# A change to a kernel

A Trainium2 kernel in raw Bass. Each change is traced through the code before it is run; then its result is given, and at the end why.

## The inputs

From the reference program:

~~~python
D_MODEL = 1024
BATCH = 1
SEQ = 512
DEPTH = 1
CHUNK = 128
RET_HEADS = 4
RET_DK = 128
RET_DV = 256
RET_QK_W = RET_HEADS * RET_DK
RET_V_W = RET_HEADS * RET_DV
SGU_GROUPS = 4
SGU_W = 1024
SGU_GW = SGU_W // SGU_GROUPS
D_FF = 2816
CONV_W = 3
ROPE_BASE = 10000.0
EPS = 1e-6
IN_SPLITS = (RET_QK_W, RET_QK_W, RET_V_W, RET_V_W, SGU_W, SGU_W, D_MODEL, D_MODEL)
IN_W = sum(IN_SPLITS)
HEAD_DIM = 64
A_HEADS = 8
A_KV_HEADS = 2
IDX_HEADS = 8
IDX_DIM = 64
TOPK_MAX = 256
B_HEADS = 8
B_KV_HEADS = 2
WINDOW = 128
Q_BLOCK = 128
D_FF_2 = 4 * D_MODEL
ROPE_THETA = 10000.0
RMS_EPS = 1e-6
LN_EPS = 1e-6
A_Q = A_HEADS * HEAD_DIM
A_KV = A_KV_HEADS * HEAD_DIM
IDX_Q = IDX_HEADS * IDX_DIM
B_Q = B_HEADS * HEAD_DIM
B_KV = B_KV_HEADS * HEAD_DIM
SPLIT_SIZES = (A_Q, A_KV, A_KV, IDX_Q, IDX_DIM, IDX_HEADS, B_Q, B_KV, B_KV, D_MODEL, D_MODEL)
D_IN = sum(SPLIT_SIZES)
_drawn_inputs = setup_inputs
def setup_inputs(seed=0):
    out = dict(first_inputs(seed))
    for name, value in second_inputs(seed + 1).items():
        if name != "x":
            out[name + "_2"] = value
    return out
def setup_inputs(seed=0):
    import zlib
    import numpy as np
    out = dict(_drawn_inputs(seed))
    spreads = {}
    factors = {'sgu_ln_b': 3.733,
     'b_spatial': 4.121,
     'conv_b': 3.042,
     'attn_norm_w_2': 8.0,
     'idx_k_norm_w_2': 8.0,
     'idx_k_norm_b_2': 8.0,
     'sinks_2': 41.012,
     'mlp_norm_w_2': 4.093,
     'final_norm_w_2': 8.05}
    for name, (base, spread) in spreads.items():
        noise = np.random.default_rng([zlib.crc32(name.encode()), seed]).standard_normal(out[name].shape)
        drawn = base * np.exp(spread * noise) if base else spread * noise
        out[name] = __import__('jax').numpy.asarray(drawn.astype(out[name].dtype))
    for name, factor in factors.items():
        out[name] = (out[name] * factor).astype(out[name].dtype)
    return out
~~~

## The kernel

This version passes the check below. Parts that the changes do not touch are left out, as marked.

~~~python
import concourse.bass as bass
from concourse import mybir
from contextlib import ExitStack
P = 128
D = 1024
S = 512
NT = S // P
KT = D // P
RET_H, RET_DK, RET_DV = 4, 128, 256
SGU_G = 4
FF = 2816
FB = FF // P
FF2 = 4096
HD = 64
HEADS, KV_HEADS = 8, 2
TOPK = min(256, S // 4)
EPS = 1e-6
NEG = -1.0e30
LOWEST = -3.0e38
STRIP = (2 * NT - 1) * P
IN1_G = 2 * RET_H * RET_DK + RET_H * RET_DV
IN1_U = IN1_G + RET_H * RET_DV
# ... lines 23 to 31 left out
IB_W = IN2_BQ - IN2_IQ2
PAIRS = 2 * NT * HEADS
TILE = [0, 1, 2, 3, 3, 2, 1, 0]
HEAD = [0, 4, 1, 5, 2, 6, 3, 7]
GA_IN = 7
GA_PARTS = 4 * (KT - GA_IN)
PARTS = [2 + 4 * n for n in range(GA_PARTS)] + [23 + n * 11 // 13 for n in range(13)] + [34, 34, 35]
A_T_AT = [2, 3, 4, 5, 6]
def part_of(n):
    if n < GA_PARTS:
        return 0, GA_IN + n // 4, n % 4, 4
    n -= GA_PARTS
    return 1, n // 2, n % 2, 2
def pair(kind, p):
    return [(kind, 2 * p), (kind, 2 * p + 1)] if 0 <= p < PAIRS // 2 else []
# ... lines 47 to 63 left out
def in_order(rank):
    return [e for step in ATTENTION for e in sorted(step, key=rank)]
def later(kind, ranks):
    steps = [[] for _ in range(len(ATTENTION) + 1)]
    for p, step in enumerate(ATTENTION):
        for e in sorted(step, key=lambda e: ranks[p % 2].get(e[0], 4)):
            steps[p + (e[0] == kind)].append(e)
    return [e for p, step in enumerate(steps)
            for e in sorted(step, key=lambda e: 3 if e[0] == kind else ranks[p % 2].get(e[0], 4))]
def has_ticket(kind, n):
    if kind == "part":
        return part_of(n)[2] == part_of(n)[3] - 1
    return kind not in ("values", "sums", "o_split")
ATTENTION = attention_steps()
EVENTS = [e for step in ATTENTION for e in step]
ACT_EVENTS = in_order(lambda e: {"logits": 0, "probs_T": 1, "out_T": 2, "o_split": 4}.get(e[0], 3))
DVE_EVENTS = later("out_T", {0: {"logits": 0, "probs_T": 1, "sums": 2}, 1: {"probs_T": 0, "sums": 1, "logits": 2}})
TICKETED = [e for e in EVENTS if has_ticket(*e)]
RETENTION = [("scores", 0), ("scores", 1), ("values", 0), ("scores", 2), ("values", 1),
             ("scores", 3), ("values", 2), ("values", 3)]
TICKETS = [("h1", 8), ("qkvg", 8), ("conv_cols", 1), ("spatial_T", 1), ("vg", 12), ("qk_T", 8), ("g_end", 4), ("ret", 24), ("sv", 8),
# ... lines 85 to 90 left out
UNITS = [("qkvg", 12), ("sv", 4), ("u", 4), ("a_ret", 4), ("y_ret", 4), ("a_sgu", 4), ("y_sgu", 4),
# ... lines 92 to 94 left out
def starts(parts):
    at, out = 0, {}
    for name, n in parts:
        out[name] = at
        at += n
    return out, at
T0, N_TICKETS = starts(TICKETS)
ROTATING, COLUMN_BANK, VALUES_BANK = 5, 5, 6
PROBS_B, PROBS_A = 8, 8
LATE_COLUMNS = ((1, KT - 2), (1, KT - 1))
def banks():
    out, rotating = [], 0
    for t in range(N_TICKETS):
        n = t - T0["attention"]
        if not 0 <= n < len(TICKETED):
            out.append(t % 8)
        elif TICKETED[n][0] == "part" and part_of(TICKETED[n][1])[:2] not in LATE_COLUMNS:
            out.append(COLUMN_BANK)
        else:
            out.append(rotating % ROTATING)
            rotating += 1
    return out
BANK = banks()
TURN = [BANK[:t].count(BANK[t]) for t in range(N_TICKETS)]
U0, N_UNITS = starts(UNITS)
UNIT = 2048
GIVEN = [0, *range(U0["out1"], N_UNITS)]
JOINT = {phase: U0[phase] + n - 2 for phase, n in (("out1", 4), ("down1", FB // 2), ("out2", 4))}
NEXT = {"out1": "up1", "down1": "kv_iq", "out2": "up2"}
def slot_tables():
    slot, free = {u: u % 2 for u in range(N_UNITS)}, {u: u for u in range(N_UNITS)}
    for phase, u in JOINT.items():
        slot[u], slot[u + 1] = (phase, 0), u % 2
        free[u], free[u + 1] = u - 1, u
        if phase in NEXT:
            slot[u + 2], slot[u + 3] = (u + 1) % 2, (phase, 1)
            free[u + 2], free[u + 3], free[u + 4] = u + 1, u + 1, u + 3
    return slot, free
SLOT, FREE = slot_tables()
def raw_count(u):
    return 32 * (u // 2 + u % 2)
def hi_count(u):
    return sum((v in GIVEN) == (u in GIVEN) for v in range(u + 1))
def event(kind, n):
    return T0["attention"] + TICKETED.index((kind, n))
def column_ticket(which, c):
    return event("part", next(n for n in range(len(PARTS)) if part_of(n)[:2] == (which, c) and has_ticket("part", n)))
B_KV = [T0["b_kv_0"], T0["b_kv_0"] + 1, T0["b_kv_1"], T0["b_kv_1"] + 1]
G_B = [T0["g_b_0"], T0["g_b_1"], T0["g_b_2"]] + [T0["g_b_3"] + n for n in range(5)]
G_A = [T0["g_a"] + c for c in range(GA_IN)] + [column_ticket(0, c) for c in range(GA_IN, KT)]
Y_B = [column_ticket(1, c) for c in range(KT)]
OTB_AT = 40
HI_AT = {1: U0["y_b"], GA_PARTS + 1: U0["y_b"] + 1, GA_PARTS + 9: U0["y_a"]}
def completion_order():
    order = list(range(N_TICKETS))
    for phase, h in (("out1", "h2"), ("down1", "h3"), ("out2", "h4")):
        o, h, k = T0[phase], T0[h], T0["kv_iq"]
        after = [o, o + 1, o + 2, o + 3, o + 4, h, h + 1, o + 5, o + 6, h + 2, h + 3, o + 7]
        if phase == "down1":
            after += [k, h + 4, h + 5, k + 1, h + 6, h + 7, k + 2, k + 3]
        for n, t in enumerate(after):
            order[t] = o + n
    return order
ORDER = completion_order()
FF2_Q = FF2 // 1024
PRODUCTS = ("A11 B11", "A12 B21", "S1 T1", "S2 T2", "S4 B22", "S3 T3", "A22 T4")
LOADS = ("B11", "B21", "B12", "B22")
CHAIN = {0: "a", 1: "b", 2: "c", 3: "a", 4: "c", 5: "a", 6: "a"}
OPENS = (0, 1, 2)
TO_X = ((0, 0), (0, 0), (2, 1), (0, 1), (0, 1), (2, 1), (2, 0))
VECTOR_LOW = (2, 3, 5, 6)
BETWEEN = (("up", 0), ("down", 0), ("down", 1), ("up", 1), ("down", 2), ("down", 3), ("up", 2), ("down", 4), ("down", 5),
           ("up", 3), ("down", 6))
def second_mlp():
    up = [[("up", q, j) for j in range(4)] for q in range(FF2_Q)]
    down = [[("down", q, n) for n in range(7)] for q in range(FF2_Q)]
    out = up[0][2:]
    for q in range(FF2_Q - 1):
        out += [up[q + 1][n] if kind == "up" else down[q][n] for kind, n in BETWEEN]
    return out + down[FF2_Q - 1]
STREAM = second_mlp()
AT = {step: v for v, step in enumerate(STREAM)}
RAW_SLOTS, W_SLOTS, A_SLOTS = 5, 3, 3
def low_count(v):
    by_vector = [kind == "down" and n in VECTOR_LOW for kind, _, n in STREAM]
    return by_vector[v], by_vector[:v + 1].count(by_vector[v])
def raw_places():
    free = [(None, s) for s in range(RAW_SLOTS)]
    place, turn, after, used = {}, {}, {}, [0] * RAW_SLOTS
    for v, (kind, q, j) in enumerate(STREAM):
        names = [j] if kind == "up" else LOADS if j == 0 else ()
        for name in names:
            freed, s = free.pop(0)
            used[s] += 1
            place[kind, q, name], turn[kind, q, name], after[kind, q, name] = s, used[s], freed
        if kind == "up":
            free.append((v, place[kind, q, j]))
        elif j >= 3:
            free.append((v, place[kind, q, {3: "B11", 4: "B22", 5: "B12", 6: "B21"}[j]]))
    return place, turn, after
PLACE, RAW_TURN, RAW_AFTER = raw_places()
HELD = {"B11": "B11", "B21": "B21", "B12": "B12", "B22": "B22", "T1": "B11", "T2": "B11", "T3": "B12", "T4": "B21"}
ADDS = ("T1", "T2", "T3", "T4")
TOKEN_SUMS = ("S3", "S1", "S2", "S4")
def tail_banks():
    out = []
    for kind, q, j in STREAM:
        for k in range(2):
            if kind == "up":
                out.append((2 + 2 * (j % 2) if q == 0 else 2 if j == 0 else 6 * (q % 2)) + k)
            else:
                out.append({"a": 6 * (q % 2), "b": 2, "c": 4}[CHAIN[j]] + k)
    return out
TAIL_BANK = tail_banks()
class Count:
    def __init__(self, engine, sem):
        self.engine, self.sem, self.n = engine, sem, 0
    def up(self, instruction):
        instruction.then_inc(self.sem, 1)
        self.n += 1
    def wait(self):
        if self.n:
            self.engine.wait_ge(self.sem, self.n)
    def take(self, n=1):
        self.n += n
        self.engine.wait_ge(self.sem, self.n)
def two_blocks(nc: bass.Bass, a, out: bass.AP):
    f32 = mybir.dt.float32
    f32r = mybir.dt.float32r
    ALU = mybir.AluOpType
    ACT = mybir.ActivationFunctionType
    ctx = ExitStack()
    with ctx:
        BASE = (nc.sbuf_base + 31) // 32 * 32
        KB = 1024
        def at(name, shape, offset, dt=f32):
            return nc.alloc_sbuf_tensor_at(name, shape, dt, offset=int(BASE + offset))
# ... lines 232 to 247 left out
        A = small0 + 3776 + 832
# ... lines 249 to 343 left out
        spare = {(phase, n): [at(f"{part}_{phase}_{n}", [P, UNIT], A + k * KB, f32r)
                              for part, k in zip(("spare_hi", "spare_lo"), pair)]
                 for phase, pairs in spare_at.items() for n, pair in enumerate(pairs)}
        def tail_raw_of(v):
            kind, q, j = STREAM[v]
            name = j if kind == "up" else HELD[PRODUCTS[j].split()[1]]
            return tail_raw[PLACE[kind, q, name]]
        def tail_slot(v):
            s = U0["up2"] % 2
            return [(w_hi[:, s, :], w_lo[:, s, :]), (tail_hi3[:, :], tail_lo3[:, :]),
                    (w_hi[:, 1 - s, :], w_lo[:, 1 - s, :])][v % W_SLOTS]
        def tokens_of(q, name):
            if name == "S3":
                return s3[:, :, :]
            k, t = {"A11": (0, 0), "S2": (0, 0), "A12": (1, 0), "S4": (1, 0), "A21": (0, 1), "S1": (0, 1),
                    "A22": (1, 1)}[name]
            return f2[q % 2][:, 4 * k:4 * k + 4, t * S // 2:(t + 1) * S // 2]
        def probs_of(s):
            return probs_b[:, s % PROBS_B, :] if s < NT * HEADS else probs_a[:, s % PROBS_A, :]
        def slot_of(u):
            s = SLOT[u]
            return (w_hi[:, s, :], w_lo[:, s, :]) if s in (0, 1) else [tile[:, :] for tile in spare[s]]
        ps = ctx.enter_context(nc.psum_tensor("ps", [P, 8, S], f32))
        def sem(name):
            return ctx.enter_context(nc.semaphore(name))
# ... lines 369 to 413 left out
        gated = sem("gated")
        f_hi_made = sem("f_hi_made")
        f_made = sem("f_made")
        ik_stats = sem("ik_stats")
        ik_rms = sem("ik_rms")
        i_rotated = sem("i_rotated")
        b_rotated = sem("b_rotated")
        a_rotated = sem("a_rotated")
        probs_made = sem("probs_made")
        sigmoids_made = sem("sigmoids_made")
        sinks_arg = sem("sinks_arg")
        sinks_exp = sem("sinks_exp")
        ri_made = sem("ri_made")
        o_made = sem("o_made")
        oTa_made = sem("oTa_made")
        values_made = [sem(f"values_made{g}") for g in range(KV_HEADS)]
        tail_loaded = [sem(f"tail_loaded{s}") for s in range(RAW_SLOTS)]
        tail_hi = sem("tail_hi")
        tail_low = [sem("tail_low_pool"), sem("tail_low_dve")]
        tail_started = sem("tail_started")
        tail_ready = sem("tail_ready")
        tail_taken = sem("tail_taken")
        weights_added = sem("weights_added")
        tokens_added = sem("tokens_added")
        squared = sem("squared")
        a_hi_made = sem("a_hi_made")
        a_lo_made = sem("a_lo_made")
        out_made = sem("out_made")
        stored = sem("stored")
        def bank(t):
            return ps[:, BANK[t], :]
        def await_psum(engine, t, i=0):
            engine.wait_ge(psum_ready, i * 8 + (ORDER[t] + 1))
        def await_evacuated(engine, t, i=0):
            engine.wait_ge(evacuated[BANK[t]], i + (TURN[t] + 1))
        def await_loaded(engine, kind, q, name):
            engine.wait_ge(tail_loaded[PLACE[kind, q, name]], 32 * RAW_TURN[kind, q, name])
        def await_low(engine, v):
            by_vector, n = low_count(v)
            engine.wait_ge(tail_low[by_vector], n)
        block = ctx.enter_context(nc.Block())
        @block.sync
        def _(sp):
            def load(u, src, k, i=0, per=0):
                if u >= 2 or per:
                    sp.wait_ge(unit_split, i * (2 * per) + 2 * (u - 1))
                if len(src.shape) == 4:
                    dst = raw[:, u % 2, :].rearrange("p (k h n) -> p k h n", k=k, h=2)
                    parts = [(dst[:, :, h, :], src[:, :, h, :]) for h in range(2)]
                else:
                    dst = raw[:, u % 2, 0:k * src.shape[2]].rearrange("p (k n) -> p k n", k=k)
                    parts = [(dst[:, h:h + k // 2, :], src[:, h:h + k // 2, :]) for h in (0, k // 2)]
                for h, (part, of) in enumerate(parts):
                    sp.dma_start(part, of).then_inc(raw_loaded[u % 2] if u or per else first_loaded[h], 16)
            def load_heads(u, src):
                sp.wait_ge(unit_split, 2 * (u - 1))
                dst = raw[:, u % 2, :].rearrange("p (k n) -> p k n", k=4)
                for g in range(KV_HEADS):
                    of = src[g * 4 * HD:(g + 1) * 4 * HD, :].rearrange("(k p) n -> p k n", p=HD)
                    sp.dma_start(dst[g * HD:(g + 1) * HD, :, :], of).then_inc(raw_loaded[u % 2], 16)
            def load_x(t):
                sp.dma_start(x[:, t, :], a["x"][0, t * P:(t + 1) * P, :]).then_inc(x_loaded[t], 16)
            load_x(0)
            load_x(1)
            def rows(name):
                return a[name].rearrange("(k p) n -> p k n", p=P)
            def wide(name, c, n=512):
                w = rows(name)
                return [w[:, h * 4:h * 4 + 4, c:c + n] for h in range(2)]
# ... lines 483 to 507 left out
            def narrow(phase, name, c, n=4):
                for j in range(n):
                    load(U0[phase] + j, rows(name)[:, :, c + j * 256:c + j * 256 + 256], KT)
# ... lines 511 to 515 left out
            def long(phase, name, n, row0=0):
                w = rows(name)
                with sp.Fori(0, n // 2) as i:
                    for j in range(2):
                        load(U0[phase] + j, w[:, bass.ds(i * 4 + (row0 + 2 * j), 2), :], 2, i, 2)
                if n % 2:
                    load(U0[phase] + n - 1, w[:, row0 + 2 * n - 2:row0 + 2 * n, :], 2)
# ... lines 523 to 529 left out
            def load_wide2(phase, c, n=512):
                for h, src in enumerate(wide("w_in2", c, n)):
                    load(U0[phase] + h, src, 4)
# ... lines 533 to 580 left out
        def _(pool):
            def split(u, i=0, n=UNIT):
                s = u % 2
                hi, lo = slot_of(u)
                given = u in GIVEN
                if not given:
                    pool.wait_ge(raw_loaded[s], i * 32 + raw_count(u))
                    if u >= 2:
                        pool.wait_ge(unit_started, i * 2 + FREE[u])
                    nc.gpsimd.tensor_tensor(hi[:, 0:n], raw[:, s, 0:n], zero.broadcast_to([P, n]),
                                            ALU.add).then_inc(unit_hi, 1)
                pool.wait_ge(hi_given if given else unit_hi, i * 2 + hi_count(u))
                for half in range(2):
                    c = slice(half * n // 2, (half + 1) * n // 2)
                    nc.gpsimd.tensor_tensor(lo[:, c], raw[:, s, c], hi[:, c].bitcast(f32),
                                            ALU.subtract).then_inc(unit_split, 1)
            def split_all(u, end):
                if u % 2:
                    split(u)
                    u += 1
                with pool.Fori(0, (end - u) // 2) as i:
                    for s in range(2):
                        split(u + s, i)
                if (end - u) % 2:
                    split(end - 1)
            nc.gpsimd.memset(zero, 0.0).then_inc(zero_set, 1)
            pool.wait_ge(zero_set, 1)
            pool.wait_ge(hi_given, 1)
            pool.wait_ge(unit_split, 1)
            half = slice(UNIT // 2, UNIT)
            nc.gpsimd.tensor_tensor(w_lo[:, 0, half], raw[:, 0, half], w_hi[:, 0, half].bitcast(f32),
                                    ALU.subtract).then_inc(unit_split, 1)
            split(1)
            split_all(2, U0["out1"])
            for u in range(U0["out1"], U0["up1"]):
                split(u)
            split_all(U0["up1"] + 2, JOINT["down1"])
            for u in range(JOINT["down1"], U0["kv_iq"]):
                split(u)
            split_all(U0["g_b"] + 2, U0["out2"])
            for u in range(U0["out2"], U0["up2"]):
                split(u)
            for v in range(len(STREAM)):
                if low_count(v)[0]:
                    continue
                hi, lo = tail_slot(v)
                pool.wait_ge(tail_hi, v + 1)
                nc.gpsimd.tensor_tensor(lo[:, 0:UNIT // 2], tail_raw_of(v)[:, 0:UNIT // 2],
                                        hi[:, 0:UNIT // 2].bitcast(f32), ALU.subtract)
                nc.gpsimd.tensor_tensor(lo[:, UNIT // 2:UNIT], tail_raw_of(v)[:, UNIT // 2:UNIT],
                                        hi[:, UNIT // 2:UNIT].bitcast(f32), ALU.subtract).then_inc(tail_low[0], 1)
        @block.tensor
        def _(pe):
            h_in = Count(pe, h_made)
            def claim(t, i=0):
                if TURN[t]:
                    pe.wait_ge(evacuated[BANK[t]], i + TURN[t])
            def three(dst, a_hi, a_lo, b_hi, b_lo, start, stop, onto=False):
                first = nc.tensor.matmul(dst, a_hi, b_hi, start=start, stop=False, skip_group_check=onto)
                nc.tensor.matmul(dst, a_hi, b_lo, start=False, stop=False, skip_group_check=onto)
                return first, nc.tensor.matmul(dst, a_lo, b_hi, start=False, stop=stop, skip_group_check=onto)
            def weights(u, k, n, i=0, per=0, wait=True):
                if wait:
                    pe.wait_ge(unit_split, i * (2 * per) + 2 * (u + 1))
                pair = slot_of(u + per)
                return [w[:, 0:k * n].rearrange("p (k n) -> p k n", k=k) for w in pair]
# ... lines 647 to 665 left out
            def column(u, t, k, n, c, r_hi, r_lo, i=0, per=0, ready=None):
                hi, lo = weights(u, k, n, i, per, wait=c == 0)
                claim(t, i)
                for kk in range(k):
                    if ready:
                        ready(kk)
                    cc = slice(c * P, (c + 1) * P)
                    first, last = three(bank(t), hi[:, kk, cc], lo[:, kk, cc], r_hi[:, kk, :],
                                        r_lo[:, kk, :], kk == 0, kk == k - 1)
                    if c == 0 and kk == 0:
                        first.then_inc(unit_started, 1)
                last.then_inc(psum_ready, 1)
            def unit_T(u, t, k, n, r_hi, r_lo, i=0, per=0, ready=None):
                for c in range(n // P):
                    column(u, t + c, k, n, c, r_hi, r_lo, i, per, None if c else ready)
            def h1_transposes(tt, half):
                h_in.take()
                transposes(T0["h1"] + 4 * half + tt, [h_rows[:, 4 * half + n, tt * P:(tt + 1) * P] for n in range(4)])
# ... lines 684 to 758 left out
            def long(phase, n, l_hi, l_lo, ready, after=None):
                for j in range(n - 2):
                    unit_L(U0[phase] + j, T0[phase], 2 * j, l_hi, l_lo, j == 0, False, ready)
                if phase in JOINT:
                    last_two_L(U0[phase] + n - 2, T0[phase], 2 * n - 4, l_hi, l_lo, ready, after)
                else:
                    for j in range(n - 2, n):
                        unit_L(U0[phase] + j, T0[phase], 2 * j, l_hi, l_lo, False, j == n - 1, ready)
            def transposes(t, blocks, width=P):
                claim(t)
                for n, src in enumerate(blocks):
                    k = src.shape[0]
                    last = nc.tensor.transpose(ps[:, BANK[t], n * width:n * width + width], src, ident[0:k, 0:k])
                last.then_inc(psum_ready, 1)
            def h_transposes(phase, tt):
                h_in.take()
                for half in range(2):
                    transposes(T0[phase] + 2 * tt + half,
                               [h_rows[:, 4 * half + n, tt * P:(tt + 1) * P] for n in range(4)])
            def warm(t, n):
                for _ in range(n):
                    nc.tensor.matmul(bank(t), idle[:, 0:P], idle[:, P:P + S], start=True, stop=True)
            def await_h(phase, tt):
                for half in range(2):
                    await_evacuated(pe, T0[phase] + 2 * tt + half)
            def narrow(phase, r_hi, r_lo, ready=None):
                for j in range(4):
                    unit_T(U0[phase] + j, T0[phase] + 2 * j, KT, 256, r_hi, r_lo, ready=ready if j == 0 else None)
            def wide(phase, n=512):
                for h in range(2):
                    unit_N(U0[phase] + h, T0[phase], 4, n, 4 * h, h == 0, h == 1)
            def table_transposes():
                pe.wait_ge(tables_loaded, 16 * 9)
                transposes(T0["conv_cols"], [conv_rows[:, n, :] for n in range(4)], 2 * FB)
                transposes(T0["spatial_T"], [spatial[:, g, :] for g in range(SGU_G)])
# ... lines 794 to 874 left out
            def head_pairs(src, tt, t):
                transposes(t, [src[:, tt, r * P:(r + 1) * P] for r in range(4)])
            def await_tickets(base, n):
                for t in range(base, base + n):
                    await_evacuated(pe, t)
            def index_scores(tt):
                n = (tt + 1) * P
                for h in range(HEADS):
                    t = T0[f"index{tt}"] + h
                    claim(t)
                    r = slice(HD * (h % 2), HD * (h % 2) + HD)
                    nc.tensor.matmul(ps[:, BANK[t], 0:n], qT_a[r, h // 2, tt * P:(tt + 1) * P], kT_a[r, 0:n],
                                     start=True, stop=True).then_inc(psum_ready, 1)
            def gb_column(c):
                column(U0["g_b"] + c // 2, G_B[c], KT, 256, c % 2, hT_hi, hT_lo)
# ... lines 890 to 950 left out
            def swa_value(kb, g):
                return bkv[:, kb, P + g * HD:P + (g + 1) * HD]
            def dsa_value(kb, g):
                return kn[:, kb, P + g * HD:P + (g + 1) * HD]
# ... lines 955 to 1013 left out
            def claim_tail(e):
                b = TAIL_BANK[e]
                if b in TAIL_BANK[:e]:
                    pe.wait_ge(tail_taken, max(n for n in range(e) if TAIL_BANK[n] == b) + 1)
                else:
                    pe.wait_ge(evacuated[b], BANK.count(b))
                return ps[:, b, :]
            def up2_unit(v):
                hi, lo = [w.rearrange("p (k n) -> p k n", k=KT) for w in tail_slot(v)]
                await_low(pe, v)
                for c in range(2):
                    dst = claim_tail(2 * v + c)
                    cc = slice(c * P, (c + 1) * P)
                    for kk in range(KT):
                        first, last = three(dst, hi[:, kk, cc], lo[:, kk, cc], hT_hi[:, kk, :], hT_lo[:, kk, :],
                                            kk == 0, kk == KT - 1)
                        if c == 0 and kk == 0:
                            first.then_inc(tail_started, 1)
                    last.then_inc(tail_ready, 1)
# ... lines 1033 to 1051 left out
        FIRST_ACT = [("square", 0), ("square", 1), ("high", 0), ("hT", 0, 0), ("high", 1), ("high", 2), ("square", 2),
                     ("hT", 1, 0), ("square", 3), ("hT", 2, 0), ("hT", 3, 0)] + [("hT", tt, 1) for tt in range(NT)]
        FIRST_DVE = [("rows", 0, 0), ("low", 0), ("hT", 0, 0), ("low", 1), ("rows", 1, 0), ("rows", 2, 0), ("hT", 1, 0),
                     ("rows", 3, 0), ("hT", 2, 0), ("rows", 0, 1), ("hT", 3, 0), ("rows", 1, 1), ("hT", 0, 1),
                     ("rows", 2, 1), ("hT", 1, 1), ("rows", 3, 1), ("hT", 2, 1), ("hT", 3, 1)]
        STEPS = [("A", 0), ("B", 0), ("A", 1), ("C", 0), ("B", 1), ("A", 2), ("C", 1), ("B", 2),
                 ("A", 3), ("C", 2), ("B", 3), ("C", 3)]
        @block.scalar
        def _(act):
# ... lines 1061 to 1065 left out
            def evacuate(t, dst, func, src=None):
                await_psum(act, t)
                nc.scalar.activation(dst, bank(t) if src is None else src, func).then_inc(evacuated[BANK[t]], 1)
            def give_hi(u, i=0, per=0, started=False, n=UNIT):
                s = u % 2
                act.wait_ge(raw_loaded[s], i * (16 * per) + raw_count(u))
                if started:
                    act.wait_ge(unit_started, FREE[u])
                nc.scalar.activation(slot_of(u)[0][:, 0:n], raw[:, s, 0:n], ACT.Copy).then_inc(hi_given, 1)
            def load_gain(n, src):
                act.dma_start(gain[:, n, :], src.partition_broadcast(P)).then_inc(gains_loaded, 16)
            def root_table():
                step.up(nc.scalar.activation(sq[:, 1:2], eps, ACT.Sqrt))
# ... lines 1079 to 1113 left out
            for which, tt, *part in FIRST_ACT:
# ... lines 1115 to 1123 left out
                elif which == "high":
                    c = slice(UNIT // 2, UNIT) if tt == 2 else slice(tt * UNIT // 4, (tt + 1) * UNIT // 4)
                    act.wait_ge(first_loaded[tt // 2], 16)
                    nc.scalar.activation(w_hi[:, 0, c], raw[:, 0, c], ACT.Copy).then_inc(
                        hi_given if tt == 2 else first_hi, 1)
                else:
# ... lines 1130 to 1136 left out
            def decay_exp(h):
                act.wait_ge(decay_arg, h + 1)
                nc.scalar.activation(decay[:, h % 2, :], decay[:, h % 2, :], ACT.Exp).then_inc(decay_made, 1)
# ... lines 1140 to 1214 left out
            def up_unit(j, i=0):
# ... lines 1216 to 1218 left out
                for c in range(2):
                    await_psum(act, t + c, i)
                    col = i * 4 + (j + c * FB)
                    nc.scalar.activation(taps[:, j % 2, c, :], bank(t + c), ACT.Identity,
                                         bias=conv[:, 3, bass.ds(col, 1)],
                                         scale=conv[:, 1, bass.ds(col, 1)]).then_inc(centre, 1)
                if j or not isinstance(i, int):
                    give_hi(U0["up1"] + j + 2, i, 4)
# ... lines 1227 to 1230 left out
                nc.scalar.activation(f_hi[:, bass.ds(i * 4 + j, 1), :], taps[:, j % 2, 0:1, :],
                                     ACT.Copy).then_inc(f_hi_made, 1)
            for j in range(4):
                up_unit(j)
# ... lines 1235 to 1246 left out
            def evacuate_pairs(t, dst):
                evacuate(t, dst.rearrange("p (r g d) -> p g r d", r=4, g=2), ACT.Copy,
                         bank(t).rearrange("p (g r d) -> p g r d", g=2, r=4))
            def evacuate_T(base, dst):
                for tt in range(NT):
                    evacuate(base + tt, dst[:, :, tt * P:(tt + 1) * P], ACT.Copy,
                             bank(base + tt).rearrange("p (r n) -> p r n", r=4))
            def index_positive(tt):
                n = (tt + 1) * P
                for h in range(HEADS):
                    s = (tt - 1) * HEADS + h
                    t = T0[f"index{tt}"] + h
                    await_psum(act, t)
                    if s >= HEADS:
                        act.wait_ge(hot, 2 * KT + s - HEADS + 1)
                    nc.scalar.activation(relu[:, h, 0:n], ps[:, BANK[t], 0:n],
                                         ACT.Relu).then_inc(evacuated[BANK[t]], 1)
            def evacuate_bkv(tt):
                evacuate(B_KV[tt], bkv[:, tt, :], ACT.Copy, ps[:, BANK[B_KV[tt]], 0:2 * P])
            def gate_b(c):
                evacuate(G_B[c], sig_b[:, c, :], ACT.Sigmoid)
# ... lines 1268 to 1315 left out
            for kind, s in ACT_EVENTS:
# ... lines 1317 to 1334 left out
                elif kind == "probs_T" and s % 2:
# ... lines 1336 to 1338 left out
                    if s >= 4:
                        act.wait_ge(values_made[1], s // 2 - 1)
                    evacuate(t, probs_T[:, s % 4, 0:nk * P], ACT.Copy, ps[:, BANK[t], 0:nk * P])
                elif kind == "out_T":
                    t = event("out_T", s)
                    if s:
                        act.wait_ge(o_made, s)
                    evacuate(t, ri_T[:, :], ACT.Copy)
                elif kind == "o_split":
                    tok = slice(TILE[s] * P, (TILE[s] + 1) * P)
                    act.wait_ge(o_made, s + 1)
                    hi_out.up(nc.scalar.activation(oTa_hi[:, :, tok], oTb[:, :, tok], ACT.Copy))
                elif kind == "a_T":
                    t = event("a_T", s)
                    if s < NT:
                        evacuate(t, qT_a[:, :, s * P:(s + 1) * P], ACT.Copy, bank(t).rearrange("p (r n) -> p r n", r=4))
                    else:
                        evacuate(t, kT_a[:, :], ACT.Copy)
                elif kind == "part":
                    which, c, part, parts = part_of(s)
                    if which == 0 and part == parts - 1:
                        evacuate(G_A[c], sig_a[:, c, :], ACT.Copy)
                    if s in HI_AT:
                        give_hi(HI_AT[s], started=True)
# ... lines 1363 to 1368 left out
            for c in range(KT):
# ... lines 1370 to 1373 left out
                hot_in.take()
                hi_out.up(nc.scalar.activation(m2_hi[:, c, :], sig_a[:, c, :], ACT.Copy))
            root_table()
            for u in range(JOINT["out2"], U0["up2"] + 2):
                give_hi(u, started=True)
            boundary("plain", T0["out2"], T0["h4"])
            def tail_high(v):
                kind, q, j = STREAM[v]
                if kind == "up":
                    await_loaded(act, kind, q, j)
                else:
                    w = PRODUCTS[j].split()[1]
                    if w[0] == "B":
                        await_loaded(act, kind, q, w)
                    else:
                        act.wait_ge(weights_added, 4 * q + ADDS.index(w) + 1)
                if v < 2:
                    act.wait_ge(unit_started, U0["up2"] + 1)
                else:
                    act.wait_ge(tail_started, v - 1)
                nc.scalar.activation(tail_slot(v)[0], tail_raw_of(v), ACT.Copy).then_inc(tail_hi, 1)
            def token_high(v):
                kind, q, n = STREAM[v]
                a_n = 7 * q + n
                name = PRODUCTS[n].split()[0]
                if name[0] == "A":
                    act.wait_ge(squared, 8 * q + (4 if name == "A11" else 8))
                else:
                    act.wait_ge(tokens_added, 4 * q + TOKEN_SUMS.index(name) + 1)
                if a_n >= A_SLOTS:
                    before = AT["down", (a_n - A_SLOTS) // 7, (a_n - A_SLOTS) % 7]
                    act.wait_ge(tail_started, before + 2)
                else:
                    act.wait_ge(tail_started, 1)
                nc.scalar.activation(a_hi[:, a_n % A_SLOTS, :, :], tokens_of(q, name), ACT.Copy).then_inc(a_hi_made, 1)
            def square(v, c):
                kind, q, j = STREAM[v]
                if kind == "up":
                    chunk = f2[q % 2][:, 2 * j + c, :]
                    act.wait_ge(tail_taken, 2 * v + c + 1)
                    nc.scalar.activation(chunk, chunk, ACT.Square).then_inc(squared, 1)
# ... lines 1415 to 1419 left out
            N = len(STREAM)
            for at_v in range(N):
                if at_v:
                    square(at_v - 1, 1)
                if at_v + 2 < N:
                    if STREAM[at_v + 2][0] == "down":
                        token_high(at_v + 2)
                    tail_high(at_v + 2)
                square(at_v, 0)
            root_table()
            for tt in range(2):
# ... lines 1431 to 1436 left out
                rms_out.up(nc.scalar.activation(rms[:, 2 * tt + 1:2 * tt + 2], sq[:, 3:4], ACT.Sqrt,
                                                bias=eps, scale=1.0 / D))
            for half in (1, 0):
                for tt in (2, 3):
# ... lines 1441 to 1452 left out
        def _(dve):
# ... lines 1454 to 1459 left out
            V = nc.vector
            def boundary(kind, tin, tout, post, pre):
                for which, tt in STEPS:
                    c = 2 * tt + (which == "B")
                    tok = slice(tt * P, (tt + 1) * P)
                    if which == "A" and kind == "norm":
# ... lines 1466 to 1477 left out
                        row = x[:, tt, :].rearrange("p (k n) -> p k n", k=KT)
                        V.tensor_tensor(row, row, h_added[:, :, tok], ALU.add).then_inc(x_added, 1)
                    elif which == "A" and kind == "plain":
                        for half in range(2):
                            t = tin + 2 * tt + half
                            cc = slice(half * 512, half * 512 + 512)
                            await_psum(dve, t)
                            V.tensor_tensor(x[:, tt, cc], bank(t), x[:, tt, cc], ALU.add).then_inc(evacuated[BANK[t]], 1)
                    elif which == "B":
                        rms_in.take()
# ... lines 1488 to 1495 left out
                    elif which == "C":
                        for half in range(2):
# ... lines 1498 to 1500 left out
                            V.tensor_tensor(hT_lo[dst], bank(t).rearrange("p (k n) -> p k n", k=4),
                                            hT_hi[dst].bitcast(f32), ALU.subtract).then_inc(evacuated[BANK[t]], 1)
            def low(u, n=UNIT):
                hi, lo = slot_of(u)
                dve.wait_ge(hi_given, hi_count(u))
                for c in (slice(0, n // 2), slice(n // 2, n)):
                    V.tensor_tensor(lo[:, c], raw[:, u % 2, c], hi[:, c].bitcast(f32),
                                    ALU.subtract).then_inc(unit_split, 1)
# ... lines 1509 to 1565 left out
            last_rope = [step]
            def rope(src, dst, heads, half, table, tt, tmp, tile_of, count):
                n = heads * 2 * half
                view = [P, heads, 2, half]
# ... lines 1570 to 1589 left out
            def decay_args(h):
                if h:
                    dve.wait_ge(decay_arg, h)
                step.up(V.tensor_scalar(decay[:, h % 2, :], distance[:, :], 0.0, lg[:, h:h + 1], ALU.max, ALU.mult))
                step.up(V.tensor_scalar(decay[:, 2, :], distance[:, :], 0.0, gm[0][:, 4 + h:5 + h], ALU.min, ALU.mult))
                step.wait()
                V.tensor_tensor(decay[:, h % 2, :], decay[:, h % 2, :], decay[:, 2, :], ALU.add).then_inc(decay_arg, 1)
            decay_args(0)
            decay_args(1)
# ... lines 1599 to 1651 left out
            for tt in range(NT):
# ... lines 1653 to 1656 left out
                step.wait()
                V.tensor_tensor(sv[:, tt, :], sv[:, tt, :], gain[:, 1, :], ALU.add).then_inc(sv_normed, 1)
            for tt in range(NT):
                for half in range(2):
# ... lines 1661 to 1665 left out
            def y_low(c):
                hi_in.take()
                lo_out.up(V.tensor_tensor(yT_lo[:, c, :], uT[:, c, :], yT_hi[:, c, :].bitcast(f32), ALU.subtract))
            dve.wait_ge(spatial_b_loaded, 16)
            for c in range(KT):
                t = T0["mix"] + c
                await_psum(dve, t)
                V.tensor_tensor(mix_t[:, c % 2, :].rearrange("p (n q) -> p n q", n=NT),
                                bank(t).rearrange("p (n q) -> p n q", n=NT),
                                spatial_b[:, None, c // 2, :].broadcast_to([P, NT, P]),
                                ALU.add).then_inc(evacuated[BANK[t]], 1)
                await_evacuated(dve, t)
                await_evacuated(dve, T0["u"] + c)
# ... lines 1679 to 1682 left out
            def gate(t, gates, g_ticket, c):
                await_psum(dve, t)
                await_evacuated(dve, g_ticket)
                V.tensor_tensor(gates[:, c, :], bank(t), gates[:, c, :], ALU.mult).then_inc(evacuated[BANK[t]], 1)
            def gate_and_merge(base, gates, other, merged, g_tickets, hi, lo, other_tickets, late=None):
                def low(c):
                    hi_in.take()
                    lo_out.up(V.tensor_tensor(lo[:, c, :], merged[:, c, :], hi[:, c, :].bitcast(f32), ALU.subtract))
# ... lines 1691 to 1700 left out
            def columns(phase):
                return [T0[phase] + c for c in range(KT)]
# ... lines 1703 to 1709 left out
            def up_unit(j, i=0):
                t = T0["up1"] + 2 * j
                for c in range(2):
# ... lines 1713 to 1715 left out
                    V.scalar_tensor_tensor(tap[:, 1:S], ps[:, BANK[t + c], 0:S - 1], conv[:, 0, bass.ds(col, 1)],
                                           tap[:, 1:S], ALU.mult, ALU.add).then_inc(left, 1)
                    dve.wait_ge(left, i * 8 + (2 * j + c + 1))
                    V.scalar_tensor_tensor(tap[:, 0:S - 1], ps[:, BANK[t + c], 1:S], conv[:, 2, bass.ds(col, 1)],
                                           tap[:, 0:S - 1], ALU.mult, ALU.add).then_inc(evacuated[BANK[t + c]], 1)
                dve.wait_ge(gelu_made, i * 4 + (j + 1))
                await_evacuated(dve, t + 1, i)
# ... lines 1723 to 1771 left out
            def index_score(tt):
                n = (tt + 1) * P
                sc = score[tt]
                for h in range(HEADS):
                    await_evacuated(dve, T0[f"index{tt}"] + h)
                    w = ib[:, tt, 256 + HD + h:257 + HD + h]
                    if h == 0:
# ... lines 1779 to 1832 left out
            for kind, s in DVE_EVENTS:
                turn, h = s // HEADS, HEAD[s % HEADS]
                if kind == "logits":
# ... lines 1836 to 1848 left out
                    if s % HEADS == HEADS - 1 and not branch:
                        await_evacuated(dve, t)
                        V.tensor_tensor(sink_e[:, turn % 2, :], nm[:, turn % 2, :], sink, ALU.add).then_inc(sinks_arg, 1)
                    k = s - OTB_AT - 1
                    if 0 <= k < NT:
# ... lines 1854 to 1902 left out
            def take(v, k):
# ... lines 1904 to 1912 left out
                else:
# ... lines 1914 to 1916 left out
                    dve.wait_ge(tail_ready, e + 1)
                    V.tensor_tensor(row, ps[:, TAIL_BANK[e], :], row, ALU.add).then_inc(tail_taken, 1)
            def raw_part(q, name):
                return tail_raw[PLACE["down", q, HELD[name]]]
            def weight_sum(q, name):
                out = raw_part(q, name)
                if name == "T1":
                    await_loaded(dve, "down", q, "B11")
                    await_loaded(dve, "down", q, "B12")
                    await_low(dve, AT["down", q, 0])
                    made = V.tensor_tensor(out, raw_part(q, "B12"), out, ALU.subtract)
                elif name == "T2":
                    await_loaded(dve, "down", q, "B22")
                    await_low(dve, AT["down", q, 2])
                    made = V.tensor_tensor(out, raw_part(q, "B22"), out, ALU.subtract)
                elif name == "T3":
                    await_loaded(dve, "down", q, "B22")
                    dve.wait_ge(weights_added, 4 * q + 1)
                    made = V.tensor_tensor(out, raw_part(q, "B22"), out, ALU.subtract)
                else:
                    await_low(dve, AT["down", q, 1])
                    dve.wait_ge(weights_added, 4 * q + 2)
                    made = V.tensor_tensor(out, out, raw_part(q, "T2"), ALU.subtract)
                made.then_inc(weights_added, 1)
            def token_sum(q, name):
# ... lines 1942 to 1947 left out
                elif name == "S1":
                    dve.wait_ge(squared, 8 * q + 8)
                    dve.wait_ge(tokens_added, 4 * q + 1)
                    made = V.tensor_tensor(out, out, tokens_of(q, "A22"), ALU.add)
                elif name == "S2":
                    dve.wait_ge(tokens_added, 4 * q + 2)
# ... lines 1954 to 1960 left out
            def token_low(v):
                kind, q, n = STREAM[v]
                a_n = 7 * q + n
                dve.wait_ge(a_hi_made, a_n + 1)
                V.tensor_tensor(a_lo[:, a_n % A_SLOTS, :, :], tokens_of(q, PRODUCTS[n].split()[0]),
                                a_hi[:, a_n % A_SLOTS, :, :].bitcast(f32), ALU.subtract).then_inc(a_lo_made, 1)
            def weight_low(v):
                hi, lo = tail_slot(v)
                dve.wait_ge(tail_hi, v + 1)
                V.tensor_tensor(lo, tail_raw_of(v), hi.bitcast(f32), ALU.subtract).then_inc(tail_low[1], 1)
            N = len(STREAM)
            for at_v in range(N - 1):
                if at_v:
                    take(at_v - 1, 1)
                kind, q, n = STREAM[at_v]
                coming = next((c for c in range(FF2_Q) if AT["down", c, 0] - at_v in (1, 2)), None)
                if kind == "down" and n < 2:
                    token_sum(q, TOKEN_SUMS[2 + n])
                if coming is not None:
                    token_sum(coming, TOKEN_SUMS[2 - (AT["down", coming, 0] - at_v)])
                nearest = STREAM[at_v + 1]
                if nearest[0] == "down" and 2 <= nearest[2] <= 4:
                    weight_sum(nearest[1], ADDS[nearest[2] - 1])
                if at_v + 2 < N and STREAM[at_v + 2][0] == "down":
                    token_low(at_v + 2)
                    if low_count(at_v + 2)[0]:
                        weight_low(at_v + 2)
                if coming is not None and AT["down", coming, 0] - at_v == 1:
                    weight_sum(coming, "T1")
                take(at_v, 0)
            def root(tt):
                rms_in.take()
                r = rstd[:, 2 * tt + 1:2 * tt + 2]
                step.up(V.reciprocal(r, rms[:, 2 * tt + 1:2 * tt + 2]))
                step.wait()
                return r
            def final_gain(tt, half):
                cc = slice(half * S, half * S + S)
                step.up(V.tensor_tensor(out_rows[:, tt, cc], x[:, tt, cc], gain[:, 1, cc], ALU.mult))
            take(N - 2, 1)
            for tt in range(2):
                V.scalar_tensor_tensor(out_rows[:, tt, :], x[:, tt, :], root(tt), gain[:, 1, :],
                                       ALU.mult, ALU.mult).then_inc(out_made, 1)
            dve.wait_ge(tail_taken, 2 * N - 2)
            for tt in (2, 3):
                final_gain(tt, 1)
            dve.wait_ge(tail_squares, 2)
            V.tensor_scalar(tail_eps, tail_sq[:, 2:4], 1.0 / D, EPS, ALU.mult, ALU.add).then_inc(tail_bias, 1)
            for k in range(2):
                take(N - 1, k)
# ... lines 2011 to 2018 left out
_INS = {"x": "x", "g_pre_mix": "g_pre_mix", "w_in": "w_in", "ret_decay_logit": "ret_decay_logit",
# ... lines 2020 to 2027 left out
_LAYERED = {"attn_norm", "w_in2", "ik_norm_w", "ik_norm_b", "w_branch_a", "w_branch_b", "w_out2",
            "mlp_norm", "w_up2", "w_down2"}
def _tables(np):
    def rope(half):
        inv = (1.0 / (10000.0 ** (np.arange(half, dtype=np.float64) / half))).astype(np.float32)
        ang = np.arange(S, dtype=np.float32)[:, None] * inv[None, :]
        c, s = np.cos(ang.astype(np.float64)), np.sin(ang.astype(np.float64))
        t = np.stack([c, -s, s], axis=1).astype(np.float32)
        return np.ascontiguousarray(t.reshape(NT, P, 3, half).transpose(1, 0, 2, 3))
    q, k = np.arange(P)[:, None], np.arange(P)[None, :]
    band = np.concatenate([np.where(k > q, 0.0, NEG), np.where(k <= q, 0.0, NEG)], axis=1)
    distance = np.arange(STRIP)[None, :] - (NT - 1) * P - np.arange(P)[:, None]
    return {"rope1": rope(RET_DK // 2), "rope2": rope(HD // 2), "band": band.astype(np.float32),
            "distance": distance.astype(np.float32), "ident": np.eye(P, dtype=np.float32)}
def kernel(**inputs):
# ... lines 2043 to 2048 left out
    def declare(name, array):
        arrays[f"in_{name}"] = array
        a[name] = nc.dram_tensor(f"in_{name}", array.shape, _mybir.dt.from_np(array.dtype),
                                 kind="ExternalInput").ap()
# ... lines 2053 to 2058 left out
    out = nc.dram_tensor("out", (1, S, D), _mybir.dt.float32, kind="ExternalOutput").ap()
# ... lines 2060 to 2063 left out
~~~

## The check

Each version is built for the chip and then run in the instruction-level simulator with its race detector on. The run must end, and the outputs must be finite and agree with the reference within bounds. A version can fail by a data race, a semaphore race, a deadlock, NaN or inf, wrong values, a read of memory that it has not written, or a refusal by the build. The simulator fills memory that was never written with NaN and refuses most reads of bytes that still belong to an earlier tile. The race detector takes semaphore waits and drains, with what follows from them, as order. Queue order serves between TensorE's matmuls and transposes, except in the row-tile case below; on another engine it does not order a compute instruction's write after an earlier compute instruction's read, whatever the distance. It also counts as data races, when nothing orders them, two engines on one PSUM bank and 32-partition quadrant, reads included; two matmuls from different row tiles of one tiling mode into one bank and quadrant; and two Pool instructions in which different Q7 cores both read or both write the same 16 partitions, the cores being counted from each operand's start partition. A wait on an engine's compute instruction covers its earlier compute instructions. Most reads of SBUF or PSUM bytes last written under another tensor's name are refused, padding included.

## Change 1, to the kernel above

~~~diff
--- before.py
+++ after.py
@@ -176,8 +176,8 @@
 AT = {step: v for v, step in enumerate(STREAM)}
 RAW_SLOTS, W_SLOTS, A_SLOTS = 5, 3, 3
 def low_count(v):
-    by_vector = [kind == "down" and n in VECTOR_LOW for kind, _, n in STREAM]
-    return by_vector[v], by_vector[:v + 1].count(by_vector[v])
+    maker = [2 if kind == "up" else 1 if n in VECTOR_LOW else 0 for kind, _, n in STREAM]
+    return maker[v], maker[:v + 1].count(maker[v])
 def raw_places():
     free = [(None, s) for s in range(RAW_SLOTS)]
     place, turn, after, used = {}, {}, {}, [0] * RAW_SLOTS
@@ -429,7 +429,8 @@
         values_made = [sem(f"values_made{g}") for g in range(KV_HEADS)]
         tail_loaded = [sem(f"tail_loaded{s}") for s in range(RAW_SLOTS)]
         tail_hi = sem("tail_hi")
-        tail_low = [sem("tail_low_pool"), sem("tail_low_dve")]
+        tail_low = [sem("tail_low_pool"), sem("tail_low_dve"), sem("tail_low_dma")]
+        tail_negated = sem("tail_negated")
         tail_started = sem("tail_started")
         tail_ready = sem("tail_ready")
         tail_taken = sem("tail_taken")
@@ -449,8 +450,8 @@
         def await_loaded(engine, kind, q, name):
             engine.wait_ge(tail_loaded[PLACE[kind, q, name]], 32 * RAW_TURN[kind, q, name])
         def await_low(engine, v):
-            by_vector, n = low_count(v)
-            engine.wait_ge(tail_low[by_vector], n)
+            maker, n = low_count(v)
+            engine.wait_ge(tail_low[maker], 32 * n if maker == 2 else n)
         block = ctx.enter_context(nc.Block())
         @block.sync
         def _(sp):
@@ -621,9 +622,16 @@
             for u in range(U0["out2"], U0["up2"]):
                 split(u)
             for v in range(len(STREAM)):
-                if low_count(v)[0]:
+                maker, n = low_count(v)
+                if maker == 1:
                     continue
                 hi, lo = tail_slot(v)
+                if maker == 2:
+                    pool.wait_ge(tail_negated, n)
+                    for half in range(2):
+                        c = slice(half * UNIT // 2, (half + 1) * UNIT // 2)
+                        pool.dma_start(lo[:, c], tail_raw_of(v)[:, c], accum_op=ALU.add).then_inc(tail_low[2], 16)
+                    continue
                 pool.wait_ge(tail_hi, v + 1)
                 nc.gpsimd.tensor_tensor(lo[:, 0:UNIT // 2], tail_raw_of(v)[:, 0:UNIT // 2],
                                         hi[:, 0:UNIT // 2].bitcast(f32), ALU.subtract)
@@ -1392,6 +1400,10 @@
                 else:
                     act.wait_ge(tail_started, v - 1)
                 nc.scalar.activation(tail_slot(v)[0], tail_raw_of(v), ACT.Copy).then_inc(tail_hi, 1)
+                if kind == "up":
+                    act.wait_ge(tail_hi, v + 1)
+                    nc.scalar.activation(tail_slot(v)[1], tail_slot(v)[0].bitcast(f32), ACT.Copy,
+                                         scale=-1.0).then_inc(tail_negated, 1)
             def token_high(v):
                 kind, q, n = STREAM[v]
                 a_n = 7 * q + n
@@ -1983,7 +1995,7 @@
                     weight_sum(nearest[1], ADDS[nearest[2] - 1])
                 if at_v + 2 < N and STREAM[at_v + 2][0] == "down":
                     token_low(at_v + 2)
-                    if low_count(at_v + 2)[0]:
+                    if low_count(at_v + 2)[0] == 1:
                         weight_low(at_v + 2)
                 if coming is not None and AT["down", coming, 0] - at_v == 1:
                     weight_sum(coming, "T1")
~~~

### Trace

1. The diff, in order.
   - `low_count` returns maker 2 for "up", 1 for vector-made "down" and 0 for the other "down" steps, plus a count within that maker.
   - New semaphores: a third `tail_low`, named `tail_low_dma`, and `tail_negated`.
   - `await_low` waits `32 * n` on `tail_low[2]` for maker 2.
   - Pool: for an "up" step it waits `tail_negated`, then issues two accumulating DMAs from `tail_raw_of(v)` into `lo`, each adding 16.
   - ScalarE: for "up" it waits `tail_hi` and writes `-hi` into `tail_slot(v)[1]`.
   - DVE: the test becomes `== 1`.

2. Stream by hand. `FF2_Q` is 4, so `second_mlp` gives 2 + 3·11 + 7 = 42 steps. v=0 is ("up",0,2), v=1 ("up",0,3), v=2 ("up",1,0), v=3 ("down",0,0), v=4 ("down",0,1), v=5 ("down",0,2), v=6 ("up",1,1). There are 14 "up" steps. The last is v = 24 + 9 = 33 with n = 14 and a wait of 448. The DMAs give 14·2·16 = 448, so totals agree.

3. Do the other makers still count right? For v=3, n=0 is not in `VECTOR_LOW`, so maker 0 and count 1. Pool no longer increments `tail_low[0]` for "up", so its first increment is at v=3. v=5 is maker 1, count 1, and DVE increments `tail_low[1]` once there. The changed test `== 1` keeps DVE from treating maker 2 as its own; the "down" guard in front also excludes it. Counts agree.

4. Does the new ScalarE write read a finished `hi`? `act.wait_ge(tail_hi, v + 1)` stands between, and only ScalarE raises `tail_hi`, once per v in order. At v=0 the wait is 1, at v=33 it is 34. The wait covers the same-engine read after write.

5. May ScalarE overwrite `lo` yet? The slot was last used by step v-3.
   - For v≥2 the wait is `tail_started` ≥ v-1. At v=6 that is 5, so step 4 has started. The Trainium skill's tensor-engine page says matmuls start and complete in program order, so step 3's reads are over.
   - For v=2 the value is 1: step 0 has started, after the last `up2` units.
   - For v=0 the slot is `U0["up2"] % 2`. `slot_tables` with u = `JOINT["out2"]` gives `slot[u+1] = u % 2`, that slot, and gives `up2`'s first unit the other. `unit_started` ≥ `U0["up2"] + 1` says the `up2` unit has started, so unit u+1 is over.
   - For v=1 the slot is `tail_hi3`/`tail_lo3`. Their placement is left out, so earlier holders of those bytes cannot be followed.

6. Are the operands legal? The issuing queue is GpSimd, which the Trainium skill's DMA page requires for accumulate and for cast. Both sides are SBUF. `hi.bitcast(f32)` shows `hi` is not plain f32, and a f32r destination then casts, which GpSimd also may do. The page does not say whether the two combine in one DMA; that remains a small doubt about the build. ScalarE Copy with `scale=-1.0` is an immediate. Columns 0..1023 and 1024..2047 are disjoint, so the two accumulates touch different bytes.

7. Value: `lo` starts as -hi, written by ScalarE; `tail_negated` ≥ n precedes both DMAs. At v=0 n is 1, at v=6 it is 4, at v=33 it is 14. The DMA adds raw, giving raw - hi. The bytes are written under `lo`'s own name before the accumulate reads them.

8. May a raw slot be reloaded while the DMA still reads it? `RAW_AFTER` names the step that frees it, and `load_tail` is left out, so its wait is not visible. A wait on a later PE start would cover it only through PE's `await_low`. That makes the strength of `tail_low[2]` the question.

9. What can meet the wait for `32 * n`? Pool's loop does, for v=0: `pool.wait_ge(tail_negated, 1)`, DMA 0a, DMA 0b, `continue`. For v=1: `pool.wait_ge(tail_negated, 2)`, DMA 1a, DMA 1b. Nothing there waits for 0a or 0b. All four raise `tail_low[2]` by 16.

10. Could `tail_negated` = 2 imply DMA 0 has finished? ScalarE's `tail_high(1)` takes the branch `if v < 2`, waiting `unit_started` ≥ `U0["up2"] + 1`, the same value as for v=0, besides the load of its raw slot. Neither depends on `tail_low[2]`. So 0a, 0b, 1a, 1b can all be in flight before PE passes `await_low(pe, 0)`, which wants 32. The value 32 can be 0a plus 0b, or 0a plus 1a, or partial counts of all four.

11. Does queue order close this? The Trainium skill's DMA page states that DMAs on the same queue are not ordered at completion, and that when two in flight share a semaphore, a wait for the earlier one's multiple can pass before it has landed. It asks for one semaphore per slot in flight. So PE may read `lo` of step 0 while 0b is still accumulating. That is also an unordered SBUF read, but it arises from the ambiguous wait.

12. The same at v=2: `tail_started` ≥ 1 needs step 0 begun, so DMA 0 was awaited, but DMA 1 was not. DMA 1 and DMA 2 then overlap, and the wait for 64 is ambiguous too. For v=6 the wait `tail_started` ≥ 5 means step 4 has started, so step 2's low was awaited and no earlier DMA remains. The exposure is at the opening steps.

13. Do the 0a and 0b pair alone cause trouble? No: a wait for both needs the sum of 32. The untouched `tail_loaded` is one semaphore per raw slot with the slot's next load named after a freeing step, which is a different arrangement from a single shared `tail_low_dma`.

14. Deadlock? Pool waits only on ScalarE, ScalarE on loads and PE starts two steps back, PE on the low parts of the current step, DMAs among them, and on the Vector engine. The chain runs forward.

15. Weighing. The counts, the hazards on `lo` in the visible slots and the values close. The shared DMA semaphore does not: steps 0 and 1, then 1 and 2, have unordered increments that can meet PE's waits for 32 and 64. The resulting data race on `lo` is secondary, as is the doubt over cast with accumulate. The forecast is a semaphore race on `tail_low_dma`, with some chance that the detector takes DMAs of one queue as ordered.

Verdict before the run: it fails with a semaphore race (chance of passing: 20 in 100).

### Result

The version failed with a semaphore race.

~~~text
SemaphoreRace: PE (I-6922) waits for semaphore $182 tail_low_dma >= 32, which can be met by Pool (I-755) (incremented it to 16), Pool (I-756) (incremented it to 32) and also by Pool (I-758) (incremented it to 48), Pool (I-759) (incremented it to 64): on hardware the wait may pass after either.
~~~

## Trying a fix

Steps 9 to 11 found this. PE's wait for 32 on `tail_low_dma` is that of step v=0; I-755 and I-756 are its halves, I-758 and I-759 those of v=1. Pool must await the earlier pair, `32 * (n - 1)`, before issuing another.

~~~diff
--- before.py
+++ after.py
@@ -629,4 +629,6 @@
                 if maker == 2:
                     pool.wait_ge(tail_negated, n)
+                    if n > 1:
+                        pool.wait_ge(tail_low[2], 32 * (n - 1))
                     for half in range(2):
                         c = slice(half * UNIT // 2, (half + 1) * UNIT // 2)
~~~

Each later pair is now ordered after the increments that the earlier wait counts, so 32, 64 and up to 448 each have one meaning. No count changes and no semaphore is added. Pool waits only for DMAs already issued, which need nothing further, so no deadlock follows. What remains is whether the accumulate into the f32r `lo` keeps the small remainder or rounds raw first, and the unseen raw reload wait. Chance of passing: 73 in 100.

The patched version passed the check.

The run confirms that the one added wait is enough, and that the build takes the accumulate into `lo` with values within the bounds; the patched version was not run on a chip. The patch cures the fault. It gives up the overlap of the DMAs of v=0 with v=1 and of v=1 with v=2. From v=5 on, `tail_started` already orders the pairs, so there the wait adds nothing.

## Why change 1 failed

Step 11 gives the rule: a DMA's semaphore climbs as its engines finish, so another DMA in flight can fill a shared count. Before the change Pool's `tensor_tensor` made these halves and raised `tail_low[0]` in order, and a wait on an engine's compute instruction covers its earlier compute instructions.

On a chip the values could be wrong: PE could multiply with `lo` still holding -hi in part.

The trace in hindsight. The forecast was right. Steps 9 and 10 decided it: no wait on earlier DMAs, and 32 reachable from either pair.

False, from misreading `BETWEEN`: step 2, "v=5 is ("down",0,2)" and "v=6 is ("up",1,1)"; v=5 is ("up",1,1) and v=6 is ("down",0,2). Step 3, "v=5 is maker 1, count 1"; that is v=6. Step 7, "at v=6 it is 4"; n is 4 at v=5.

Step 12 takes v=6 for the next step with DMAs; its wait of 5 is right for v=6, but that step issues none. The next "up" is v=5, waiting for 4, so step 3 has started. The conclusion stands. Step 5 takes v=6 as its example in the same way: ScalarE writes no `lo` there. At v=5 the wait is 4, so step 3 has started and step 2's reads are over.

Step 14 leaves out ScalarE's waits on the Vector engine, for `weights_added`, `tokens_added` and `tail_taken`. The patched run ended with them in place, so they close no cycle.

The patched version keeps the accumulating DMA and its operands, and its pass settles step 6's build doubt, and steps 5 and 8, left open on unprinted lines, for the check. The secondary race on `lo` goes with the repair.

To carry over. When engine-made results become DMAs counted on one running semaphore, check whether a later DMA can be issued before the consumer has passed the earlier wait; if so, and if nothing else orders it after the earlier DMAs' completion, its increments can meet that wait, even on one queue.
